# A change to a kernel

A Trainium2 kernel in raw Bass. Each change is traced through the code before it is run; then its result is given, and at the end why.

## The inputs

From the reference program:

~~~python
D_MODEL = 2048
BATCH = 1
SEQ = 256
DEPTH = 2
CHUNK = 64
N_META = 16
N_MIXERS = 2
N_S5_LAYERS = (DEPTH + 1) // 2
N_ATT_LAYERS = DEPTH // 2
EPS = 1e-6
S5_WIDTH = D_MODEL // 2
S5_GROUP = 16
S5_GROUPS = S5_WIDTH // S5_GROUP
S5_STATE = 64
DT_MIN = 1e-3
DT_MAX = 1e-1
HEAD_DIM = 64
N_HEADS = D_MODEL // HEAD_DIM
N_KV = N_HEADS // 8
GQA = N_HEADS // N_KV
Q_WIDTH = N_HEADS * HEAD_DIM
KV_WIDTH = N_KV * HEAD_DIM
WINDOW = 128
WINDOW_CHUNKS = WINDOW // CHUNK
REL_BUCKETS = 32
REL_MAX_DIST = 128
D_FF = 4 * D_MODEL
kernel_name = "hybrid_s5_swa_sink_streaming_trunk"
~~~

The reference program's inputs, by name, type and shape:

~~~text
x: float32 [1, 256, 2048]
meta_tokens: float32 [16, 2048]
norm_mix_gain: float32 [2, 2048]
norm_mlp_gain: float32 [2, 2048]
s5_w_in: float32 [1, 2048, 1024]
s5_log_dt: float32 [1, 64]
s5_a_re: float32 [1, 64, 64]
s5_a_im: float32 [1, 64, 64]
s5_b_re: float32 [1, 64, 64, 16]
s5_b_im: float32 [1, 64, 64, 16]
s5_c_re: float32 [1, 64, 16, 64]
s5_c_im: float32 [1, 64, 16, 64]
s5_d: float32 [1, 1024]
s5_w_glu: float32 [1, 1024, 1024]
s5_b_glu: float32 [1, 1024]
s5_w_out: float32 [1, 1024, 2048]
attn_w_qkv: float32 [1, 2048, 2560]
attn_q_gain: float32 [1, 64]
attn_k_gain: float32 [1, 64]
attn_sinks: float32 [1, 32]
attn_w_o: float32 [1, 2048, 2048]
rel_bias_table: float32 [32, 32]
mlp_w1: float32 [2, 2048, 8192]
mlp_w2: float32 [2, 8192, 2048]
~~~

## The kernel

This version passes the check below. Parts that the changes do not touch are left out, as marked.

~~~python
import math
from contextlib import ExitStack
import numpy as np
import concourse.bass as bass
from concourse import mybir
F32, F32R, I32 = mybir.dt.float32, mybir.dt.float32r, mybir.dt.int32
ACT, ALU, AX = mybir.ActivationFunctionType, mybir.AluOpType, mybir.AxisListType
D, NMETA, SEQ = 2048, 16, 256
L = NMETA + SEQ
KT = D // 128
EPS = 1e-6
WIDTH, GROUPS, GCH, STATE = D // 2, 64, 16, 64
CT = WIDTH // 128
PAIRS = GROUPS // 2
CHUNKS = L // 2
# ... lines 16 to 18 left out
KEYS = 2 * CHUNK + NMETA
MH = NMETA // 2
WIN = slice(MH, MH + 2 * CHUNK)
BLOCK = CHUNK + NMETA
# ... lines 23 to 44 left out
V_GAIN, V_D, V_BGLU, V_QG, V_KG, NVEC = 0, 64, 72, 80, 81, 82
REL0 = L - 1
# ... lines 47 to 67 left out
def trunk(nc, x, meta, g_mix, g_mlp, w_in, log_dt, a_re, a_im, b_re, b_im, c_re, c_im, d_skip,
          w_glu, b_glu, w_out, w_qkv, q_gain, k_gain, sinks, w_o, rel_table, w1, w2,
          consts, onehot, out):
    ctx = ExitStack()
    sems = {}
    def sem(name):
        if name not in sems:
            sems[name] = ctx.enter_context(nc.semaphore(name))
        return sems[name]
    def sb(name, shape, dt=F32):
        return ctx.enter_context(nc.sbuf_tensor(name, shape, dt))
    def at(offset, name, shape, dt=F32):
        with ExitStack() as st:
            if offset:
                st.enter_context(nc.sbuf_tensor(f"below_{name}", [128, offset // 4], F32))
            return st.enter_context(nc.sbuf_tensor(name, shape, dt))
# ... lines 84 to 86 left out
    def twice(table, i):
        return view(table[:, 4 * i:4 * i + 4, :], BOTH)
    def by_pair(t):
        if not isinstance(t, bass.AP):
            t = t[:, :, :]
        return t.rearrange("p k (a c) -> p k a c", a=4)
    def view(ap, dims):
        return bass.AP(ap.tensor, ap.offset, [list(ap.ap[0])] + [list(d) for d in dims])
    with ctx:
        h = sb("h", [128, KT, L])
        raw = sb("raw", [128, RING, 2, 512])
        cst = sb("cst", [128, 6, 128])
        vecs = sb("vecs", [128, NVEC])
        hbglu = sb("hbglu", [128, 8])
        sinkb = sb("sinkb", [128, NH])
        var = sb("var", [128, L])
        rs0 = sb("rs0", [128, L])
        rstd = sb("rstd", [128, L])
# ... lines 105 to 107 left out
        acc = ctx.enter_context(nc.psum_tensor("acc", [128, 8, 512], F32))
        ident, ones, block64 = cst[:, 0, :], cst[:, 1, :], cst[:, 2, :]
        mask2, mask32 = cst[:, 3, :], cst[:, 4, :]
        steps, mask8, mask16 = cst[:, 5, 0:25], cst[:, 5, 32:40], cst[:, 5, 40:56]
        HG, A0, AR, WS = 0, 34816, 52224, 139264
        whi = at(WS, "whi", [128, RING, 2, 512], F32R)
        wlo = at(WS + 16384, "wlo", [128, RING, 2, 512], F32R)
        hg_hi = at(HG, "hg_hi", [128, KT, L], F32R)
        hg_lo = at(HG + 17408, "hg_lo", [128, KT, L], F32R)
        a_hi = at(A0, "a_hi", [128, CT, L], F32R)
        a_lo = at(A0 + 8704, "a_lo", [128, CT, L], F32R)
        rbuf = at(AR, "rbuf", [128, 4, L])
        asq = at(AR + 4352, "asq", [128, 4, L])
        sqb = at(AR + 8704, "sqb", [128, 4, L])
        ssq = at(AR + 13056, "ssq", [128, 4, L])
        hg = at(HG, "hg", [128, KT, L])
        wb = at(HG + 17408, "wb", [128, CT, 2, 2, 128])
        gt = at(HG + 17408, "gt", [128, CT, 2, L], F32R)
        g_hi, g_lo = gt[:, :, 0, :], gt[:, :, 1, :]
        u = at(A0, "u", [128, CT, L])
        rot = at(A0 + 8704, "rot", [128, 2, 4 * CHUNKS])
        angs = at(AR + 69760, "angs", [128, PAIRS, 25])
        ms2 = at(A0 + 11904, "ms2", [128, D // 8])
        angr = at(AR + 61568, "angr", [128, PAIRS, 25])
        ca = at(AR, "ca", [128, 2, 2, CT, 128])
        craw = at(AR, "craw", [128, 2, 4, 128])
        braw = at(AR + 16384, "braw", [PAIRS, 2, 2 * STATE * GCH])
        bp = at(AR + 16384, "bp", [128, 2, 2, PAIRS * 32])
        zc = [at(AR + 16384 + 4352 * k, f"zc{k}", [128, 2, 4 * CHUNKS]) for k in range(2)]
        zs = [at(AR + 25088, "zs0", [128, 2, 4 * CHUNKS]), at(AR + 32768, "zs1", [128, 2, 4 * CHUNKS])]
        tb = at(AR + 29440, "tb", [128, 2, CHUNKS])
        thb = at(AR + 30528, "thb", [128, 2, CHUNKS])
        ghb = at(AR + 31616, "ghb", [128, 2, CHUNKS])
        btmp = at(AR + 32768, "btmp", [128, 2, PAIRS, GCH])
        z = [at(A0 + 13056, "z0", [128, 2, 4 * CHUNKS]), at(AR + 37120, "z1", [128, 2, 4 * CHUNKS])]
        dssq = at(AR + 37120, "dssq", [128, 3, 128])
        biast = at(AR + 38656, "biast", [NH, NREL])
        oh = at(AR + 40000, "oh", [32, NREL])
        tbl = at(AR + 41344, "tbl", [32, NH])
        decay = [at(AR + 41472 + 2176 * k, f"decay{k}", [128, 4 * CHUNKS]) for k in range(2)]
        prow = at(AR + 41472, "prow", [PAIRS, 3, 128])
        dtrow = at(AR + 43008, "dtrow", [PAIRS, 2])
        kd = at(AR + 45824, "kd", [128, 2, CT, 128])
        warm = at(AR + 45824, "warm", [128, 128])
        prm = at(AR + 54016, "prm", [128, 27, PAIRS])
        cc = at(AR + 57472, "cc", [128, 2, PAIRS, GCH])
        cw = [at(AR + 61568 + 4096 * k, f"cw{k}", [128, 2, PAIRS, GCH]) for k in range(2)]
        bc = [at(AR + 73856 + 4096 * k, f"bc{k}", [128, 2, PAIRS, GCH]) for k in range(2)]
        vrow = at(AR + 84368, "vrow", [NVEC, 128])
# ... lines 157 to 163 stand in the diff
        bias_m = at(AR + 34816, "bias_m", [128, 2, NH, NMETA])
        qn = at(AR + 38912, "qn", [128, 4, SEQ])
        kk = at(AR + 43008, "kk", [128, NKV, (NC + 1) * BLOCK + NMETA])
        qmean = at(AR + 49664, "qmean", [128, SEQ])
        nsink = at(AR + 51200, "nsink", [128, NH])
        pnw = at(AR + 53760, "pnw", [128, HEADS, 128])
        pnm = at(AR + 57856, "pnm", [128, HEADS, NMETA])
        ptw = at(AR + 58368, "ptw", [128, HEADS, 128])
        ptm = at(AR + 62464, "ptm", [128, 128])
        small = at(AR + 62976, "small", [128, 18, HEADS])
        qsq = at(AR + 63552, "qsq", [128, 4, SEQ])
        o_sb = at(AR + 67648, "o_sb", [128, KT, SEQ])
        vpad = at(AR + 67648, "vpad", [128, 2, NMETA + CHUNK + SEQ])
        vmd = at(AR + 70336, "vmd", [128, 2, HEADS, NMETA])
        ksq = at(AR, "ksq", [128, 2, L])
        kv_ = at(AR + 2176, "kv_", [128, 2, L])
        ky = at(AR + 4352, "ky", [128, 2, L])
        vw = at(A0, "vw", [128, NC, NKV, HD])
        vm = at(A0 + 4096, "vm", [128, NKV, HEADS, HD])
        kvb = at(A0 + 12288, "kvb", [128, 4, L])
        o_hi = at(HG, "o_hi", [128, KT, SEQ], F32R)
        o_lo = at(HG + 17408, "o_lo", [128, KT, SEQ], F32R)
        hg3 = at(AR + 17408, "hg3", [128, 2, KT, L], F32R)
        hg3_hi, hg3_lo = hg3[:, 0, :, :], hg3[:, 1, :, :]
        gained = [(hg_hi, hg_lo)] * 3 + [(hg3_hi, hg3_lo)]
        def y_of(i):
            return acc[:, 6 + i % 2, 0:L].rearrange("p (r c) -> p r c", r=2)
        out_rows = at(HG, "out_rows", [128, 2, D])
# ... lines 192 to 196 left out
        def load_half(sp, h0, i, src):
            if h0 >= RING:
                sp.wait_ge(sem("lo_split"), half(h0 - RING + 1, i))
            else:
                sp.wait_ge(sem("in_used"), N_IN - RING + h0 + 1)
            sp.dma_start(raw[:, h0 % RING, :, :], src).then_inc(s_raw[h0 % RING], 16)
        def split_hi(act, h0, i=None):
# ... lines 204 to 208 left out
            nc.scalar.activation(whi[:, k, :, :], raw[:, k, :, :], ACT.Copy).then_inc(sem("hi_split"), 1)
# ... lines 210 to 228 left out
        ALLT, REAL = slice(0, L), slice(NMETA, L)
# ... lines 230 to 236 left out
        def norm_act(act, k, g, cols, written):
            act.wait_ge(*written)
            for t in range(4 * g, 4 * g + 4):
                last = nc.scalar.activation(gained[k][0][:, t, cols], h[:, t, cols], ACT.Copy,
                                            scale=vecs[:, V_GAIN + 16 * k + t:V_GAIN + 16 * k + t + 1])
# ... lines 242 to 246 left out
        def norm_dve(dve, k, g, cols):
            dve.wait_ge(sem("hg_hi_ready"), 4 * (k - 1) + g + 1)
            for t in range(4 * g, 4 * g + 4):
                last = nc.vector.scalar_tensor_tensor(
                    out=gained[k][1][:, t, cols], in0=h[:, t, cols],
                    scalar=vecs[:, V_GAIN + 16 * k + t:V_GAIN + 16 * k + t + 1],
# ... lines 253 to 257 left out
        def norm_pe(pe, k, bank, cols):
            n = cols.stop - cols.start
            for g in range(4):
                pe.wait_ge(sem("ssq_ready"), 4 * (k - 1) + g + 1)
                m = nc.tensor.matmul(acc[:, bank, 0:n], ones, ssq[:, g, cols], start=g == 0, stop=g == 3)
# ... lines 263 to 272 left out
        def norm_var_dve(dve, k, cols):
            n = cols.stop - cols.start
            dve.wait_ge(sem("stat_ready"), k + 1)
            nc.vector.tensor_scalar(var[:, cols], acc[:, STAT_BANK[k], 0:n], 1.0 / D, EPS, ALU.mult,
# ... lines 277 to 309 left out
        def mm_wide(pe, h0, bset, kt, first, last):
            pe.wait_ge(sem("lo_split"), h0 + 1)
            k = h0 % RING
            for n in range(4):
                for t in range(2):
                    cols = slice(128 * n, 128 * n + 128)
                    nc.tensor.matmul(acc[:, 4 * bset + n, :], whi[:, k, t, cols], hg3[:, :, kt + t, REAL],
                                     start=first and t == 0, stop=False, skip_group_check=True)
                    m = nc.tensor.matmul(acc[:, 4 * bset + n, 0:SEQ], wlo[:, k, t, cols], hg3_hi[:, kt + t, REAL],
                                         start=False, stop=last and t == 1, skip_group_check=True)
            m.then_inc(sem("half_used"), 1)
        def mlp1_pe(pe, c):
            h0, g0 = H_MLP1 + 32 * c, G_MLP1 + 6 * c
            for g in range(2):
                def ready(j):
                    if c == 0 and g == 0 and j % 2 == 0:
                        pe.wait_ge(sem("hg_ready"), 8 + j // 2 + 1)
                    if c == 0 and g == 0 and j == 6:
                        pe.wait_ge(sem("group_out"), g0)
                        norm_pe(pe, 3, STAT_BANK[3], REAL)
# ... lines 330 to 335 left out
            for kk_, (g, j) in enumerate(W2_ORDER):
                bank = W2_BANK[g]
                if j == 0:
                    pe.wait_ge(sem("group_out"), g0 + 1 + g // 2)
                if j == 0 and c == 0:
                    for tb in range(2):
                        for t in range(4):
                            nc.tensor.matmul(acc[:, bank + tb, 128 * t:128 * t + 128],
                                             h[:, 4 * g + t, NMETA + 128 * tb:NMETA + 128 * tb + 128], ident,
# ... lines 345 to 349 left out
                for t in range(2):
                    for tb in range(2):
                        rows = slice(128 * tb, 128 * tb + 128)
                        for n, (xx, w) in enumerate(((a_hi, whi), (a_lo, whi), (a_hi, wlo))):
                            m = nc.tensor.matmul(acc[:, bank + tb, :], xx[:, 2 * j + t, rows], w[:, k, t, :],
# ... lines 355 to 357 left out
        def mlp_dve(dve, H, G, layer, c, i, cols, last_chunk):
# ... lines 359 to 367 left out
            for j in range(32):
                ends = ENDS[layer].get(j)
                if ends is not None:
# ... lines 371 to 374 left out
                    if ends < 2:
# ... lines 376 to 383 left out
                        nc.vector.scalar_tensor_tensor(
                            out=rbuf[:, :, 0:n], in0=src, scalar=0.0,
                            in1=view(rstd[:, cols], [[0, 4], [1, n]]),
# ... lines 387 to 405 left out
        def bias_load(eng, k):
            bd = bias_dram
            if k < 2:
                eng.dma_start(bias_w[64 * k:64 * k + 64, :, :],
                              bass.AP(bd.tensor, REL0 - 2 * CHUNK + 1,
                                      [[1, 64], [NREL, NH], [1, 128]])).then_inc(sem("bias_landed"), 16)
            else:
                pr, par = (k - 2) // 2, k % 2
                first = REL0 - NMETA - CHUNK * (2 * pr + par + 1) + 1
                eng.dma_start(bias_m[64 * par:64 * par + 64, pr, :, :],
                              bass.AP(bd.tensor, first, [[1, 64], [NREL, NH], [1, NMETA]])).then_inc(sem("bias_landed"), 16)
        def mlp_act(act, H, G, layer, c, i, cols, last_chunk):
            h0, g0 = (H + 32 * c, G + 6 * c) if i is None else (H, G)
            n = cols.stop - cols.start
            for j in range(32):
# ... lines 421 to 430 left out
                if ends in (0, 1):
                    cnt = 16 * layer + ends + (2 * c if i is None else 2 * i)
                    if layer:
# ... lines 434 to 436 left out
                        nc.scalar.activation(rbuf[:, :, 0:n], acc[:, low:low + 4, n:2 * n],
                                             ACT.Copy).then_inc(sem("low_part"), 1)
# ... lines 439 to 443 left out
                    nc.scalar.activation(a_hi[:, 4 * ends:4 * ends + 4, 0:n], asq[:, :, 0:n],
                                         ACT.Copy).then_inc(sem("a_hi_ready"), 1)
# ... lines 446 to 448 left out
        (ARE, AIM, LDT, DT, LRE, LIM, MAG, F1, SH, SN, BRE, NBIM, BIM, FRE, NFIM, FIM, AR2, NAI2, AI2, MAGT, FH, FL,
         T0, T1, T2, T3, T4) = range(27)
        ANGLE_PART = [slice(0, 8), slice(8, PAIRS)]
        def P(k):
            return prm[:, k, :]
        def raw_in(k, cols=256):
            return raw[:, k, :, :].rearrange("p t (a n) -> p (t a) n", n=cols)
        IN_BANK = [0, 1, 6, 7, 0, 1, 0, 1]
        def u_count(i):
            return max(i, 1)
        @block.sync
        def _(sp):
            sp.dma_start(prow[:, 0, :], a_re[0].rearrange("(q g) p -> q (g p)", g=2)).then_inc(sem("par_landed"), 16)
            sp.dma_start(prow[:, 1, :], a_im[0].rearrange("(q g) p -> q (g p)", g=2)).then_inc(sem("par_landed"), 16)
            sp.dma_start(dtrow[:, :], log_dt[0].rearrange("(q g) -> q g", g=2)).then_inc(sem("par_landed"), 16)
            def x_block(b):
                for tb in range(2):
                    sp.dma_start(xs[:, tb, 512 * b:512 * b + 512],
                                 x[0, 128 * tb:128 * tb + 128, 512 * b:512 * b + 512]).then_inc(sem(f"x_landed{b}"), 16)
            def in_weights(k):
                if k < RING:
                    src, dst = w_in[0][512 * k:512 * k + 512, 0:256], raw_in(k)
                else:
                    sp.wait_ge(sem("in_used"), k - RING + 1)
# ... lines 473 to 487 stand in the diff
            for k in range(3, N_IN):
                in_weights(k)
            def stream(h0, w, n_groups, halves, col0=0):
                for g in range(n_groups):
                    for j in range(halves):
                        src = w[256 * j:256 * j + 256, col0 + 512 * g:col0 + 512 * g + 512]
                        load_half(sp, h0 + halves * g + j, None, src.rearrange("(t p) n -> p t n", p=128))
            def stream_mlp(H, layer):
                with sp.Fori(0, 8) as c:
                    for g in range(2):
                        for j in range(8):
                            src = w1[layer, 256 * j:256 * j + 256, bass.ds(c * 1024 + 512 * g, 512)]
                            load_half(sp, H + 8 * g + j, c, src.rearrange("(t p) n -> p t n", p=128))
                    for k, (g, j) in enumerate(W2_ORDER if layer else [(g, j) for g in range(4) for j in range(4)]):
                        src = w2[layer, bass.ds(c * 1024 + 256 * j, 256), 512 * g:512 * g + 512]
                        load_half(sp, H + 16 + k, c, src.rearrange("(t p) n -> p t n", p=128))
            stream(H_GLU, w_glu[0], 2, 4)
            stream(H_OUT, w_out[0], 4, 4)
            stream_mlp(H_MLP0, 0)
            stream(H_QKV, w_qkv[0], 1, 8, D)
            stream(H_QKV + 8, w_qkv[0], 4, 8)
            for k, (g, j) in enumerate(WO_ORDER):
                src = w_o[0, 256 * j:256 * j + 256, 512 * g:512 * g + 512]
                load_half(sp, H_WO + k, None, src.rearrange("(t p) n -> p t n", p=128))
            stream_mlp(H_MLP1, 1)
            for g in range(4):
                sp.wait_ge(sem("group_out"), G_MLP1 + 44 + g + 1)
                sp.dma_start(out[0].rearrange("(b p) n -> p b n", p=128)[:, :, 512 * g:512 * g + 512],
                             out_rows[:, :, 512 * g:512 * g + 512]).then_inc(sem("out_landed"), 16)
            sp.wait_ge(sem("out_landed"), 4 * 16)
        @block.tensor
        def _(pe):
            tr = nc.tensor.transpose
            def warm_up(n):
                for _ in range(n):
                    nc.tensor.matmul(acc[:, 0, 0:128], warm[:, :], warm[:, :], start=True, stop=True)
            pe.wait_ge(sem("warm_ready"), 1)
            warm_up(4)
            pe.wait_ge(sem("ident_landed"), 16)
            pe.wait_ge(sem("dt_spread"), 1)
            for k in range(3):
                m = tr(acc[:, 6, PAIRS * k:PAIRS * (k + 1)], prow[:, k, :], ident[0:PAIRS, 0:PAIRS])
            m.then_inc(sem("par_tr"), 1)
# ... lines 531 to 549 stand in the diff
                for c in range(GCH):
                    m = tr(acc[:, 6 + part, PAIRS * c:PAIRS * (c + 1)], braw[:, part, c::GCH],
                           ident[0:PAIRS, 0:PAIRS])
                m.then_inc(sem("b_tr"), 1)
            def c_turn(part):
                pe.wait_ge(sem(f"c_landed{part}"), 16 * 8)
                pe.wait_ge(sem("x_out"), 8)
                for t in range(4):
# ... lines 558 to 563 stand in the diff
                    m = nc.tensor.matmul(acc[:, IN_BANK[n], 0:L], raw_in(k)[:, t, 128 * n:128 * n + 128],
                                         hg[:, 4 * k + t, :], start=k == 0 and t == 0, stop=k == 3 and t == 3)
                if n:
                    m.then_inc(sem("in_used"), 1)
            def in_half(k):
                i = k // 2
                if k == 4:
                    pe.wait_ge(sem("bc_ready"), 1)
                if k == 8:
                    pe.wait_ge(sem("kd_ready"), 1)
                if k in (12, 14):
                    pe.wait_ge(sem("u_out"), u_count(i - 2))
                pe.wait_ge(s_raw[k % RING], 16 * (k // RING + 1))
                for t in range(8):
                    m = nc.tensor.matmul(acc[:, IN_BANK[i], 0:L], raw_in(k % RING, 128)[:, t, :],
# ... lines 579 to 608 stand in the diff
            pe.wait_ge(sem("ssqc_ready"), 1)
            pe.wait_ge(sem("steps_landed"), 16)
            nc.tensor.matmul(acc[0:NMETA, 2, 0:2], mask16, ssqc[:, 4:6], start=True,
                             stop=True).then_inc(sem("meta_ssq"), 1)
            in_first(3, 1)
            in_half(4)
            def wb_turn(k):
                if k == 0:
                    pe.wait_ge(sem("sums_made"), 1)
                if k == 1:
                    pe.wait_ge(sem("rstd_out"), 1)
                    pe.wait_ge(sem("cc_out"), 2)
                if k >= 2:
                    pe.wait_ge(sem("wb_ready"), k - 1)
                pe.wait_ge(sem("bp_ready"), k // 2 + 1)
                for i in range(CT):
                    m = tr(acc[:, 2 + 2 * (k % 2) + i // 4, 128 * (i % 4):128 * (i % 4) + 128],
                           bp[:, k // 2, k % 2, 128 * i:128 * i + 128], ident)
                m.then_inc(sem("wb_tr"), 1)
            wb_turn(0)
            pe.wait_ge(sem("ones_made"), 1)
            pe.wait_ge(sem("dssq_ready"), 1)
            pe.wait_ge(sem("cc_out"), 1)
            for tb in range(2):
                nc.tensor.matmul(acc[:, 4, NMETA + 128 * tb:NMETA + 128 * tb + 128], ones, dssq[:, tb, :],
                                 start=True, stop=True, skip_group_check=True)
            nc.tensor.matmul(acc[:, 4, 0:NMETA], ones[0:NMETA, :], dssq[0:NMETA, 2, 0:NMETA], start=True, stop=True,
# ... lines 636 to 670 left out
            def s5_out(i):
                bank = 6 + i % 2
# ... lines 673 to 678 left out
                for r, power, s in ((0, 0, 0), (1, 1, 0), (1, 0, 1)):
                    nc.tensor.matmul(acc[:, bank, CHUNKS * r:CHUNKS * (r + 1)], kd[:, power, i, :],
# ... lines 681 to 685 left out
                for r in range(2):
                    for part, zz, k in ((0, zc, 0), (1, zc, 1), (1, zs, 0), (0, zs, 1)):
                        for a in range(4):
                            m = nc.tensor.matmul(
                                acc[32 * a:32 * a + 32, bank, CHUNKS * r + 1:CHUNKS * (r + 1)],
# ... lines 691 to 693 left out
            def glu_part(j, n0):
# ... lines 695 to 699 left out
                for n in range(n0, n0 + 2):
                    for t in range(2):
                        for p, (w, xx) in enumerate(((whi, g_hi), (whi, g_lo), (wlo, g_hi))):
                            m = nc.tensor.matmul(acc[:, n, 0:L], w[:, k, t, 128 * n:128 * n + 128], xx[:, 2 * j + t, :],
# ... lines 704 to 738 left out
            def kv_stats():
# ... lines 740 to 742 left out
                pe.wait_ge(sem("cst_landed"), 16)
                for t in range(2):
                    nc.tensor.matmul(acc[:, t, 0:L], block64, ksq[:, t, :], start=True, stop=True)
                    for c in range(NC):
                        tr(acc[:, 2 + t, 128 * c:128 * c + 128],
                           vpad[:, t, NMETA + CHUNK * c:NMETA + CHUNK * c + 128], ident)
                    m = tr(acc[:, t, 384:512], vmd[:, t, :, :].rearrange("p a b -> p (a b)"), ident)
# ... lines 750 to 758 left out
            def q_turn(n):
                pe.wait_ge(sem("q_mean"), n + 1)
                for pr in range(2):
                    m = tr(acc[:, 2, SEQ + 128 * pr:SEQ + 128 * pr + 128], qmean[:, 128 * pr:128 * pr + 128], ident)
                m.then_inc(sem("q_turned"), 1)
            def scores(s):
# ... lines 765 to 771 left out
                for t in range(4):
                    for par in range(2):
                        rows = slice(64 * par, 64 * par + 64)
                        bank, col = (4 + par, KEYS * t) if t < 3 else (6 + par, 2 * KEYS)
                        for cp in range(2):
                            c = 2 * pr + cp
                            keys = kk[rows, n, BLOCK * c:BLOCK * c + 2 * (BLOCK + MH)]
                            m = nc.tensor.matmul(
                                acc[64 * cp:64 * cp + 64, bank, col:col + KEYS].rearrange("p (b k) -> p b k", b=2),
# ... lines 781 to 784 left out
            def turn_probs(s):
# ... lines 786 to 791 left out
                for hh in range(HEADS):
                    tr(acc[:, 2 + hh // 4, 128 * (hh % 4):128 * (hh % 4) + 128], pnw[:, hh, :], ident)
                tr(acc[:, 6, 0:128], pnm[:, :, :].rearrange("p a b -> p (a b)"),
                   ident).then_inc(sem("t_ready"), 1)
# ... lines 796 to 826 left out
            for g in range(5):
# ... lines 828 to 848 left out
                for j in range(8):
# ... lines 850 to 855 left out
                    mm_half(pe, H_QKV + 8 * g + j, None, 4 if g == 1 else 0, hg_hi, hg_lo, 2 * j, REAL, j == 0, j == 7, True,
# ... lines 857 to 864 left out
                    if g == 0:
                        pe.wait_ge(sem("group_out"), G_WO)
                    if g == 1:
                        pe.wait_ge(sem("s_read"), 8)
                    if g == 2:
                        pe.wait_ge(sem("group_out"), G_WO + 1)
                if k == 0:
                    pe.wait_ge(sem("o_first"), 1)
                elif g == 0 and (j == 1 or j % 2 == 0):
                    pe.wait_ge(sem("o_ready"), j // 2 + 1)
                mm_half(pe, H_WO + k, None, WO_BANK[g], o_hi, o_lo, 2 * j, slice(0, SEQ), j == 0, j == 7, True,
                        (lambda: q_stat(3)) if k == 0 else None)
                if k < 8:
                    attend(3, k)
            for c in range(8):
                mlp1_pe(pe, c)
        @block.scalar
        def _(act):
            act.dma_start(cst[:, 0, :], consts[:, 0:128]).then_inc(sem("ident_landed"), 16)
            act.dma_start(vrow[0:KT, :], g_mix[0].rearrange("(a b) -> a b", b=128)).then_inc(sem("gain_landed"), 16)
            act.dma_start(cst[:, 5, 0:56], consts[:, 640:696]).then_inc(sem("steps_landed"), 16)
            act.wait_ge(sem("gain_tr"), 1)
            nc.scalar.activation(vecs[:, 0:KT], acc[:, 7, 0:KT], ACT.Copy).then_inc(sem("gain_out"), 1)
            act.wait_ge(sem("gain_out"), 1)
            def x_unit(n):
# ... lines 890 to 899 stand in the diff
                nc.scalar.activation(dst_half, src, ACT.Sin, scale=SIN_FULL / 2).then_inc(sem(done), 1)
            def spread(dst, src, ready, n, done):
                act.wait_ge(sem(ready), n)
                for g in range(2):
                    ps = slice(64 * g, 64 * g + 64)
                    op = nc.scalar.activation(dst[ps, :, :].rearrange("p k (q g c) -> p k q g c", g=2, c=GCH)[:, :, :, g, :],
                                              src[ps, :, :, :], ACT.Copy)
                op.then_inc(sem(done), 1)
            x_unit(0)
            x_unit(1)
            turns(P(F1), P(SH), P(SN), "turn_ready", "turn_sines")
            def squares(part):
                act.wait_ge(sem("sums_zero"), 1)
                for b in range(2):
                    cols = slice(1024 * part, 1024 * part + 1024)
                    op = nc.scalar.activation(xs[:, b, cols], xs[:, b, cols], ACT.Square,
# ... lines 916 to 929 stand in the diff
            squares(1).then_inc(sem("ssqc_ready"), 1)
            for part in range(2):
                act.wait_ge(sem("c_tr"), part + 1)
                nc.scalar.activation(cc[:, part, :, :], acc[:, 4 + part, :].rearrange("p (q c) -> p q c", c=GCH),
                                     ACT.Copy, scale=(1.0, -1.0)[part]).then_inc(sem("cc_out"), 1)
            act.wait_ge(sem("bp_zero"), 1)
            spread(bp[:, 0, :, :], bc[0], "bc_ready", 1, "bp_ready")
            act.wait_ge(sem("bp_zero"), 2)
            spread(bp[:, 1, :, :], bc[1], "bc_ready", 2, "bp_ready")
            act.wait_ge(sem("roots_ready"), 1)
            for b in range(2):
                nc.scalar.activation(dssq[:, b, :], ident, ACT.Copy, scale=roots[:, 1, b:b + 1])
            nc.scalar.activation(dssq[0:NMETA, 2, 0:NMETA], ident[0:NMETA, 0:NMETA], ACT.Copy,
                                 scale=roots[0:NMETA, 1, 2:3]).then_inc(sem("dssq_ready"), 1)
            def decays(i):
                if i == 0:
                    act.wait_ge(sem("ones_made"), 1)
                    act.wait_ge(sem("decay_zero"), 1)
                    act.wait_ge(sem("square_ready"), 1)
                if i >= 2:
                    act.wait_ge(sem("scan_ready"), i - 1)
                for a in range(4):
                    op = nc.scalar.activation(decay[i % 2][:, CHUNKS * a + 1:CHUNKS * (a + 1)], view(ones[:, 0:1], [[0, CHUNKS - 1]]), ACT.Copy,
                                              scale=prm[:, MAGT, 4 * i + a:4 * i + a + 1])
# ... lines 954 to 963 left out
            def wb_out(k):
                act.wait_ge(sem("wb_tr"), k + 1)
                b = 2 + 2 * (k % 2)
                nc.scalar.activation(wb[:, :, k // 2, k % 2, :],
                                     acc[:, b:b + 2, :].rearrange("p b (t n) -> p (b t) n", t=4),
                                     ACT.Copy).then_inc(sem("wb_ready"), 1)
            def responses_out():
                act.wait_ge(sem("kd_tr"), 1)
                act.wait_ge(sem("steps_landed"), 16)
                for g in range(2):
                    for q in range(4):
                        op = nc.scalar.activation(kd[:, :, :, 32 * q + 16 * g:32 * q + 16 * g + 16],
                                                  acc[:, 0:2, :].rearrange("p k (i q c) -> p k i q c", i=CT, c=GCH)[:, :, :, q, :],
                                                  ACT.Copy, scale=mask8[:, 2 * q + g:2 * q + g + 1])
# ... lines 978 to 992 left out
            for i in range(CT):
# ... lines 994 to 1007 left out
                nc.scalar.activation(view(g_hi[:, i, :], BY_CHUNK), ghb[:, :, :], ACT.Copy, scale=0.5).then_inc(sem("g_hi_ready"), 1)
# ... lines 1009 to 1011 left out
            for j in range(8):
                if j % 4 == 3:
# ... lines 1014 to 1017 left out
                    for n in range(4):
                        op = nc.scalar.activation(rbuf[:, n, :], acc[:, 4 * ((G_GLU + g) % 2) + n, 0:L], ACT.Tanh,
# ... lines 1020 to 1022 left out
                    for q in range(2):
                        act.wait_ge(*((sem("group_out"), G_GLU + g + 1) if q else (sem("gate_out"), g + 1)))
                        nc.scalar.activation(a_hi[:, 4 * g + 2 * q:4 * g + 2 * q + 2, :], rbuf[:, 2 * q:2 * q + 2, :], ACT.Copy,
# ... lines 1026 to 1056 left out
            def turned(s):
                act.wait_ge(sem("t_ready"), s + 1)
                nc.scalar.activation(ptw[:, :, :].rearrange("p h (c q) -> p (h c) q", q=CHUNK)[:, :, ::-1],
                                     acc[:, 2:4, :].rearrange("p b (t q) -> p (b t) q", q=CHUNK), ACT.Copy)
                nc.scalar.activation(ptm[:, :].rearrange("p (c q) -> p c q", q=CHUNK)[:, :, ::-1],
                                     acc[:, 6, 0:128].rearrange("p (c q) -> p c q", q=CHUNK),
                                     ACT.Copy).then_inc(sem("pt_ready"), 1)
            def out_rows(s):
                n, pr = s // 2, s % 2
                act.wait_ge(sem("o_made"), s + 1)
                nc.scalar.activation(o_sb[:, 4 * n:4 * n + 4, 128 * pr:128 * pr + 128],
                                     acc[:, 7, :].rearrange("p (t q) -> p t q", t=4), ACT.Copy).then_inc(sem("o_out"), 1)
            def out_hi(n):
                act.wait_ge(sem("o_out"), 2 * n + 2)
                if n == 0:
                    act.wait_ge(sem("half_used"), H_WO)
                    nc.scalar.activation(o_hi[:, 0:2, :], o_sb[:, 0:2, :], ACT.Copy).then_inc(sem("o_hi_first"), 1)
                rows = (slice(None), slice(4 * n if n else 2, 4 * n + 4))
                nc.scalar.activation(o_hi[rows], o_sb[rows], ACT.Copy).then_inc(sem("o_hi_ready"), 1)
            def attend(n, j):
                if j == 1:
                    exps(2 * n)
                if j == 4:
                    turned(2 * n)
                    exps(2 * n + 1)
                if j == 6:
                    out_rows(2 * n)
                    turned(2 * n + 1)
# ... lines 1085 to 1107 left out
            for j in range(32):
# ... lines 1109 to 1114 left out
                if j in WO_ENDS:
                    norm_act(act, 3, WO_ENDS[j], REAL, (sem("group_out"), G_WO + WO_ENDS[j] + 1))
            mlp_act(act, H_MLP1, G_MLP1, 1, 0, None, REAL, False)
            with act.Fori(1, 7) as c:
                mlp_act(act, H_MLP1, G_MLP1, 1, None, c, REAL, False)
            mlp_act(act, H_MLP1, G_MLP1, 1, 7, None, REAL, True)
        @block.gpsimd
        def _(pool):
# ... lines 1123 to 1139 left out
            pool.dma_start(sinkb[:, :], bass.AP(sinks.tensor, sinks.offset, [[0, 128], [1, NH]])).then_inc(sem("sink_landed"), 16)
# ... lines 1141 to 1165 left out
            for s in range(8):
# ... lines 1167 to 1171 left out
                tt(pnw[:, 0:4, :], e[:, :, WIN], view(rd, [[1, 4], [0, 128]]), ALU.mult)
                tt(pnm[:, 0:4, :].rearrange("p h (b k) -> p h b k", b=2), view(e, META_ENDS), view(rd, [[1, 4], [0, 2], [0, MH]]),
                   ALU.mult).then_inc(sem("p_ready"), 1)
        @block.vector
        def _(dve):
# ... lines 1177 to 1186 left out
            v.tensor_copy(prow[:, 2, :].rearrange("q (g p) -> q g p", g=2),
                          view(dtrow[:, :], [[1, 2], [0, STATE]])).then_inc(sem("dt_spread"), 1)
# ... lines 1189 to 1221 left out
            def params_2():
# ... lines 1223 to 1225 left out
                n_ = view(steps, [[0, PAIRS], [1, 25]])
# ... lines 1227 to 1246 left out
                a = step(tt(angs[:, :, :], view(P(FH), wide), n_, ALU.mult))
# ... lines 1248 to 1258 left out
                a = step(tt(angr[:, :, :], view(P(FL), wide), n_, ALU.mult))
# ... lines 1260 to 1305 left out
            def scale(dst, src, swapped, re, im, sign, done):
                f_re = view(P(re), [[0, 2], [1, PAIRS], [0, GCH]])
                f_im = view(P(im - 1), [[PAIRS, 2], [1, PAIRS], [0, GCH]]) if sign < 0 \
                    else view(P(im), [[-PAIRS, 2], [1, PAIRS], [0, GCH]])
# ... lines 1310 to 1312 left out
            def angle_sums(k):
                q = ANGLE_PART[k]
                n = q.stop - q.start
                tt(cosb[:, q, :].rearrange("p q (a b) -> p q a b", b=8),
                   view(angs[:, q, :], [[25, n], [1, 17], [0, 8]]),
                   view(angs[:, q, 17:18], [[25, n], [0, 17], [1, 8]]), ALU.add).then_inc(sem("angle_sum"), 1)
# ... lines 1319 to 1321 left out
                stt(out=flat, in0=flat, scalar=1.0, in1=flat, op0=ALU.is_ge, op1=ALU.subtract).then_inc(sem("angle_ready"), 1)
            def u_out(i):
                n = 1 if i else 2
                dve.wait_ge(sem("in_used"), 4 + 2 * (u_count(i) - 1))
                b = IN_BANK[i]
                tt(u[:, i:i + n, :], acc[:, b:b + n, 0:L], view(rstd[:, :], [[0, n], [1, L]]),
                   ALU.mult).then_inc(sem("u_out"), 1)
            def add_skip():
                dve.wait_ge(sem("kd_ready"), 1)
                for i in range(CT):
                    op = stt(out=kd[:, 0, i, :], in0=ident, scalar=vecs[:, V_D + i:V_D + i + 1], in1=kd[:, 0, i, :],
                             op0=ALU.mult, op1=ALU.add)
                op.then_inc(sem("kd_sum"), 1)
            def token_roots():
                y, vr, t = roots[:, 1, :], roots[:, 2, :], roots[:, 3, :]
                dve.wait_ge(sem("ssqc_ready"), 1)
                tt(roots[:, 0, 0:2], ssqc[:, 0:2], ssqc[:, 2:4], ALU.add)
                dve.wait_ge(sem("meta_ssq"), 1)
                v.tensor_copy(roots[0:NMETA, 0, 2:3], acc[0:NMETA, 2, 0:1]).then_inc(sem("sums_made"), 1)
                dve.wait_ge(sem("sums_made"), 1)
                link(ts(vr, roots[:, 0, :], 1.0 / D, EPS, ALU.mult, ALU.add))
                link(ts(t.bitcast(I32), vr.bitcast(I32), 1, None, ALU.logical_shift_right))
                link(ts(y.bitcast(I32), t.bitcast(I32), -1.0, float(0x5F3759DF), ALU.mult, ALU.add))
                for _ in range(3):
                    newton(y, vr, t)
# ... lines 1347 to 1353 stand in the diff
                  view(acc[:, 7, :], [[-512, 2], [1, PAIRS], [PAIRS, GCH]]), FRE, FIM, -1, "bc_ready")
            dve.wait_ge(sem("bc_ready"), 1)
            scale(bc[1], *both(bc[0]), BRE, BIM, -1, "bc_ready")
            params_3()
            angle_sums(0)
            angle_wrap(0)
            angle_sums(1)
            token_roots()
            dve.wait_ge(sem("cc_out"), 2)
            scale(cw[0], *both(cc), BRE, BIM, 1, "cw_ready")
            dve.wait_ge(sem("stat_ready"), 1)
            v.tensor_copy(rstd[:, :], acc[:, 4, 0:L]).then_inc(sem("rstd_out"), 1)
            dve.wait_ge(sem("rstd_out"), 1)
            u_out(0)
            angle_wrap(1)
            dve.wait_ge(sem("cw_ready"), 1)
            scale(cw[1], *both(cc), AR2, AI2, 1, "cw_ready")
            dve.wait_ge(sem("start_out"), 2)
            ts(hbglu[:, :], vecs[:, V_BGLU:V_BGLU + 8], 0.5, None, ALU.mult)
            link(stt(out=vecs[:, V_KG:V_KG + 1], in0=vecs[:, V_QG:V_QG + 1], scalar=HD ** -0.5,
                     in1=vecs[:, V_KG:V_KG + 1], op0=ALU.mult, op1=ALU.mult))
            dve.wait_ge(sem("cos_ready"), 1)
            def rotate_in(i):
                zz = z[i % 2]
                vin = view(acc[:, 2:6, 0:2 * CHUNKS], [[CHUNKS, 2], [512, 4], [1, CHUNKS]])
# ... lines 1379 to 1423 left out
            def s5_low(i):
                dve.wait_ge(sem("g_hi_ready"), i + 1)
                stt(out=view(g_lo[:, i, :], BY_CHUNK), in0=ghb[:, :, :], scalar=0.5, in1=view(g_hi[:, i, :], BY_CHUNK),
# ... lines 1427 to 1500 left out
            def read_scores(s, half_):
                p, root = s_sb[s % 2], small[:, 12 + s % 2, :]
                if half_ == 0:
# ... lines 1504 to 1506 left out
                    link(tt(p[:, 0:4, :].rearrange("p (t b) k -> p b t k", b=2),
                            acc[:, 4:6, 0:2 * KEYS].rearrange("p b (t k) -> p b t k", k=KEYS),
                            view(root, [[1, 2], [2, 2], [0, KEYS]]), ALU.mult))
                else:
                    tt(p[:, 4:8, :], acc[:, 4:8, 2 * KEYS:3 * KEYS],
                       view(root[:, 4:8], [[1, 4], [0, KEYS]]), ALU.mult).then_inc(sem("s_read"), 1)
            def softmax_max(s, half_):
# ... lines 1514 to 1520 left out
                ends = view(p, META_ENDS)
# ... lines 1522 to 1529 left out
            def softmax_den(s, half_):
# ... lines 1531 to 1535 left out
                if half_:
# ... lines 1537 to 1540 left out
                    tt(pnw[:, hs, :], e[:, :, WIN], view(rd, [[1, 4], [0, 128]]), ALU.mult)
                    tt(pnm[:, hs, :].rearrange("p h (b k) -> p h b k", b=2), view(e, META_ENDS),
                       view(rd, [[1, 4], [0, 2], [0, MH]]), ALU.mult).then_inc(sem("p_high_ready"), 1)
# ... lines 1544 to 1572 left out
            for j in range(40):
# ... lines 1574 to 1576 left out
                if j % 8 == 7:
                    dve.wait_ge(sem("half_used"), H_QKV + j + 1)
                    b = 4 * ((G_QKV + g) % 2)
                    if g == 0:
                        tt(kvb[:, :, :], acc[:, b:b + 4, 0:L], view(rstd[:, :], [[0, 4], [1, L]]),
# ... lines 1582 to 1584 left out
                        v.tensor_copy(vpad[:, :, 0:NMETA], kvb[:, 2:4, 0:NMETA])
                        v.tensor_copy(vpad[:, :, NMETA + CHUNK:], kvb[:, 2:4, NMETA:])
                        v.tensor_copy(vmd[:, :, :, :], view(kvb[:, 2:4, 0:NMETA], [[L, 2], [0, HEADS], [1, NMETA]])
                                      ).then_inc(sem("v_spread"), 1)
                    else:
# ... lines 1590 to 1592 left out
                        tt(qn[:, :, :].rearrange("p t (c q) -> p (t c) q", q=CHUNK)[:, :, ::-1],
                           acc[:, FIRST_Q:FIRST_Q + 2, :].rearrange("p b (c q) -> p (b c) q", q=CHUNK),
                           view(rstd[:, REAL], [[0, 4], [1, SEQ]]), ALU.mult).then_inc(sem("group_out"), 1)
# ... lines 1596 to 1606 left out
                if j == 9:
                    dve.wait_ge(sem("kv_stat"), 1)
                    ts(kv_[:, :, :], acc[:, 0:2, 0:L], EPS, None, ALU.add).then_inc(sem("kv_mean"), 1)
                    v.tensor_copy(vw[:, :, :, :].rearrange("p c (t n) d -> p t c (n d)", t=2),
                                  acc[:, 2:4, :].rearrange("p t (c e) -> p t c e", c=NC))
                    for t in range(2):
                        op = tt(vm[:, 2 * t:2 * t + 2, :, :], view(acc[:, t, 384:512], [[HD, 2], [0, HEADS], [1, HD]]),
                                view(mask8, [[0, 2], [1, HEADS], [0, HD]]), ALU.mult)
                    op.then_inc(sem("kv_read"), 1)
                if j == 10:
                    dve.wait_ge(sem("k_root"), 1)
                    newton(ky[:, :, :], kv_[:, :, :], ksq[:, :, :])
                    for n in range(NKV):
                        ps = slice(64 * (n % 2), 64 * (n % 2) + 64)
                        gain = vecs[ps, V_KG:V_KG + 1]
                        blocks = kk[ps, n, 0:(NC + 1) * BLOCK].rearrange("p (c k) -> p c k", k=BLOCK)
                        stt(out=blocks[:, 1:, MH:MH + CHUNK],
                            in0=kvb[ps, n // 2, NMETA:].rearrange("p (c k) -> p c k", k=CHUNK), scalar=gain,
                            in1=ky[ps, n // 2, NMETA:].rearrange("p (c k) -> p c k", k=CHUNK), op0=ALU.mult, op1=ALU.mult)
                        for end, m0 in ((0, 0), (MH + CHUNK, MH)):
                            op = stt(out=blocks[:, :, end:end + MH],
                                     in0=view(kvb[ps, n // 2, m0:m0 + MH], [[0, NC + 1], [1, MH]]), scalar=gain,
                                     in1=view(ky[ps, n // 2, m0:m0 + MH], [[0, NC + 1], [1, MH]]),
# ... lines 1630 to 1634 left out
            for j in range(32):
                if j in WO_ENDS:
                    g = WO_ENDS[j]
                    dve.wait_ge(sem("half_used"), H_WO + j + 1)
                    dst = h[:, 4 * g:4 * g + 4, REAL]
# ... lines 1640 to 1652 left out
                if j in WO_ENDS:
                    norm_dve(dve, 3, WO_ENDS[j], REAL)
            mlp_dve(dve, H_MLP1, G_MLP1, 1, 0, None, REAL, False)
            with dve.Fori(1, 7) as c:
                mlp_dve(dve, H_MLP1, G_MLP1, 1, None, c, REAL, False)
            mlp_dve(dve, H_MLP1, G_MLP1, 1, 7, None, REAL, True)
# ... lines 1659 to 1661 left out
def kernel(**inputs):
# ... lines 1663 to 1665 left out
    consts, onehot = shape_constants()
    arrays, args = {}, []
    for name, a in [(n, inputs[n]) for n in _INS] + [("consts", consts), ("onehot", onehot)]:
# ... lines 1669 to 1671 left out
    args.append(nc.dram_tensor("out", (1, SEQ, D), F32, kind="ExternalOutput").ap())
# ... lines 1673 to 1675 left out
~~~

## The check

Each version is built for the chip and then run in the instruction-level simulator with its race detector on. The run must end, and the outputs must be finite and agree with the reference within bounds. A version can fail by a data race, a semaphore race, a deadlock, NaN or inf, wrong values, a read of memory that it has not written, or a refusal by the build. The simulator fills memory that was never written with NaN and refuses most reads of bytes that still belong to an earlier tile.

## Change 1, to the kernel above

~~~diff
--- before.py
+++ after.py
@@ -157,7 +157,6 @@
         cosb = at(WS - 2048, "cosb", [128, PAIRS, CHUNKS])
         sinb = at(WS - 2048 + 17408, "sinb", [128, PAIRS, CHUNKS])
         xs = at(HG + 17408, "xs", [128, 2, D])
-        ms = at(A0, "ms", [NMETA, D])
         s_sb = [at(AR + 4608 * k, f"s_sb{k}", [128, HEADS, KEYS]) for k in range(2)]
         e_sb = [at(AR + 9216 + 4608 * k, f"e_sb{k}", [128, HEADS, KEYS]) for k in range(2)]
         bias_w = at(AR + 18432, "bias_w", [128, NH, 128])
@@ -473,15 +472,14 @@
                     src = w_in[0][1024 * (k % 2):1024 * (k % 2) + 1024, 64 * (k - k % 2):64 * (k - k % 2) + 128]
                     dst = raw_in(k % RING, 128)
                 sp.dma_start(dst, src.rearrange("(t p) n -> p t n", p=128)).then_inc(s_raw[k % RING], 16)
-            sp.dma_start(ms[:, :], meta).then_inc(sem("ms_landed"), 16)
+            sp.dma_start(ms2[:, :], bass.AP(meta.tensor, meta.offset,
+                                            [[D // 8, 8], [D, NMETA], [1, D // 8]])).then_inc(sem("ms2_landed"), 16)
             x_block(0)
             in_weights(0)
             x_block(1)
             for part, b in enumerate((b_re, b_im)):
                 sp.dma_start(braw[:, part, :], b[0].rearrange("(q g) p c -> q (g p c)", g=2)).then_inc(sem("b_landed"), 16)
             in_weights(1)
-            sp.dma_start(ms2[:, :], bass.AP(meta.tensor, meta.offset,
-                                            [[D // 8, 8], [D, NMETA], [1, D // 8]])).then_inc(sem("ms2_landed"), 16)
             x_block(2)
             in_weights(2)
             x_block(3)
@@ -531,19 +529,21 @@
             pe.wait_ge(sem("gain_landed"), 16)
             tr(acc[:, 7, 0:KT], vrow[0:KT, :], ident[0:KT, 0:KT]).then_inc(sem("gain_tr"), 1)
             def x_unit(n):
-                if n == 0:
-                    pe.wait_ge(sem("ms_landed"), 16)
                 if n % 2 == 0:
                     pe.wait_ge(sem(f"x_landed{n // 2}"), 32)
                 if n >= 2:
                     pe.wait_ge(sem("x_out"), n - 1)
                 for t in range(2):
                     k, bank = 2 * n + t, 2 + 2 * (n % 2) + t
-                    tr(acc[:, bank, 0:NMETA], ms[:, 128 * k:128 * k + 128], ident[0:NMETA, 0:NMETA])
                     for tb in range(2):
                         m = tr(acc[:, bank, NMETA + 128 * tb:NMETA + 128 * tb + 128],
                                xs[:, tb, 128 * k:128 * k + 128], ident)
                 m.then_inc(sem("x_tr"), 1)
+            def meta_turn():
+                pe.wait_ge(sem("ms2_landed"), 16)
+                for t in range(2):
+                    m = tr(acc[:, 7, 128 + 128 * t:256 + 128 * t], ms2[:, 128 * t:128 * t + 128], ident)
+                m.then_inc(sem("meta_tr"), 1)
             def b_turn(part):
                 pe.wait_ge(sem("b_landed"), 32)
                 pe.wait_ge(sem("start_out"), part + 1)
@@ -558,6 +558,8 @@
                     m = tr(acc[:, 4 + part, 128 * t:128 * t + 128], craw[:, part, t, :], ident)
                 m.then_inc(sem("c_tr"), 1)
             def in_first(k, n):
+                if k == 0 and n == 0:
+                    pe.wait_ge(sem("meta_out"), 1)
                 pe.wait_ge(sem("hg0_ready"), 2 * k + 2)
                 pe.wait_ge(s_raw[k], 16)
                 for t in range(4):
@@ -579,30 +581,32 @@
                                          hg[:, 8 * (k % 2) + t, :], start=k % 2 == 0 and t == 0, stop=k % 2 == 1 and t == 7)
                 m.then_inc(sem("in_used"), 1)
             warm_up(6)
+            meta_turn()
             x_unit(0)
             x_unit(1)
             warm_up(6)
             in_first(0, 0)
-            in_first(0, 1)
             x_unit(2)
-            x_unit(3)
             pe.wait_ge(sem("vec_landed"), 16 * 9)
             pe.wait_ge(sem("par_out"), 1)
             tr(acc[:, 6, 0:NVEC], vrow[:, :], ident[0:NVEC, 0:NVEC]).then_inc(sem("start_tr"), 1)
             pe.wait_ge(sem("bias_in_landed"), 32)
             pe.wait_ge(sem("gain_out"), 1)
+            pe.wait_ge(sem("meta_out"), 2)
             nc.tensor.matmul(acc[0:NH, 7, 0:NREL], tbl[:, :], oh[:, :], start=True,
                              stop=True).then_inc(sem("start_tr"), 1)
+            in_first(0, 1)
+            b_turn(0)
+            x_unit(3)
             in_first(1, 0)
-            b_turn(0)
             b_turn(1)
+            in_first(1, 1)
             x_unit(4)
-            in_first(1, 1)
             x_unit(5)
+            in_first(2, 0)
             x_unit(6)
-            in_first(2, 0)
+            in_first(2, 1)
             x_unit(7)
-            in_first(2, 1)
             c_turn(0)
             c_turn(1)
             in_first(3, 0)
@@ -890,10 +894,10 @@
                 act.wait_ge(sem("x_tr"), n + 1)
                 b = 2 + 2 * (n % 2)
                 for t in range(2):
-                    op = nc.scalar.activation(hg[:, 2 * n + t, :], acc[:, b + t, 0:L], ACT.Copy,
+                    op = nc.scalar.activation(hg[:, 2 * n + t, REAL], acc[:, b + t, REAL], ACT.Copy,
                                               scale=vecs[:, 2 * n + t:2 * n + t + 1])
                 op.then_inc(sem("hg0_ready"), 1)
-                nc.scalar.activation(h[:, 2 * n:2 * n + 2, :], acc[:, b:b + 2, 0:L], ACT.Copy).then_inc(sem("x_out"), 1)
+                nc.scalar.activation(h[:, 2 * n:2 * n + 2, REAL], acc[:, b:b + 2, REAL], ACT.Copy).then_inc(sem("x_out"), 1)
             def turns(src, dst_half, dst_full, ready, done):
                 act.wait_ge(sem(ready), 1)
                 nc.scalar.activation(dst_full, src, ACT.Sin, scale=SIN_FULL)
@@ -916,14 +920,14 @@
                                               accum_out=ssqc[:, 2 * part + b:2 * part + b + 1])
                 return op
             x_unit(2)
-            x_unit(3)
             act.wait_ge(sem("start_tr"), 1)
             nc.scalar.activation(vecs[:, KT:], acc[:, 6, KT:NVEC], ACT.Copy).then_inc(sem("start_out"), 1)
             act.wait_ge(sem("start_tr"), 2)
             nc.scalar.activation(biast[:, :], acc[0:NH, 7, 0:NREL], ACT.Copy).then_inc(sem("start_out"), 1)
+            act.dma_start(cst[:, 2, :], consts[:, 256:384]).then_inc(sem("cst_landed"), 16)
+            x_unit(3)
             squares(0)
-            act.dma_start(cst[:, 2, :], consts[:, 256:384]).then_inc(sem("cst_landed"), 16)
-            act.wait_ge(sem("ms2_landed"), 16)
+            act.wait_ge(sem("meta_tr"), 1)
             nc.scalar.activation(ms2[:, :], ms2[:, :], ACT.Square, accum_out=ssqc[:, 4:5])
             for n in range(4, 8):
                 x_unit(n)
@@ -1347,7 +1351,16 @@
                 ts(y, y, 1.0, None, ALU.mult).then_inc(sem("roots_ready"), 1)
             def both(t):
                 return t[:, :, :, :], t[:, ::-1, :, :]
+            def meta_columns():
+                turned = acc[:, 7, 128:384].rearrange("p (t b n) -> p b t n", t=2, b=8)
+                dve.wait_ge(sem("gain_out"), 1)
+                dve.wait_ge(sem("meta_tr"), 1)
+                tt(hg[:, :, 0:NMETA].rearrange("p (b t) n -> p b t n", t=2), turned,
+                   view(vecs[:, 0:KT], [[2, 8], [1, 2], [0, NMETA]]), ALU.mult).then_inc(sem("meta_out"), 1)
+                v.tensor_copy(h[:, :, 0:NMETA].rearrange("p (b t) n -> p b t n", t=2),
+                              turned).then_inc(sem("meta_out"), 1)
             params_1()
+            meta_columns()
             params_2()
             dve.wait_ge(sem("b_tr"), 2)
             scale(bc[0], acc[:, 6:8, :].rearrange("p k (c q) -> p k q c", c=GCH),
~~~

### Trace

1. Hunks in order.
 - Buffers: `ms` at A0 is dropped.
 - Sync queue: the `ms` load is dropped and the `ms2` load moves to the front, with semaphore `ms2_landed`.
 - PE `x_unit`: no meta transpose and no `ms_landed` wait. New `meta_turn` writes bank 7, columns 128:384, and increments `meta_tr`.
 - PE `in_first(0,0)` waits `meta_out` 1.
 - PE order: `meta_turn` is added, the bias matmul waits `meta_out` 2, and `in_first`, `b_turn` and `x_unit` are reordered.
 - ACT `x_unit` copies only REAL columns. `x_unit(3)` and the `cst` DMA move, and the `ms2` square waits `meta_tr`.
 - DVE: new `meta_columns` after `params_1()` reads bank 7, writes `hg` and `h` columns 0:16, and increments `meta_out` twice.

2. Does the data land where the old form put it? The `ms2` load pattern `[[D // 8, 8], [D, NMETA], [1, D // 8]]` makes partition 16b+n hold meta[n, 256b : 256b+256]. `meta_turn` with t puts ms2[16b+n, 128t+p] at acc[p, 7, 128+128t+16b+n], which is meta[n, 256b+128t+p]. That is feature tile 2b+t. `turned` splits 256 columns as (t=2, b=8, n=16) and reorders to b, t, n. The destination `"p (b t) n -> p b t n"` gives tile 2b+t. First: b=0,t=0 is tile 0. Middle: b=3,t=1 is tile 7, source column 128+128+48=304. Last: b=7,t=1 is tile 15, column 368..383. The gain view `[[2, 8], [1, 2], [0, NMETA]]` reads vecs[2b+t]. Values agree.

3. Are the operands legal? The transposes take [128,128] fp32 from SBUF with a 128 identity and write 512 bytes inside one 2 KiB bank. `tt` has one PSUM input and one SBUF input, and the Trainium skill's PSUM page permits VectorE one PSUM tensor input. Three free dimensions already occur in `angle_sums`. All accesses are fp32.

4. Are the bytes of `ms2` safe? It spans A0+11904 to A0+12928. `u` ends at A0+8704 and `z0` starts at A0+13056, while `rot` (8704 to 13056) covers it as before. ACT squares it in place, but only after `act.wait_ge(sem("meta_tr"), 1)`. That increment is on the last transpose, and PE matmuls complete in program order. PE itself waited `ms2_landed` 16, one DMA, full count. The lines that first write `rot` are left out; the square still lies in front of `ssqc_ready`, as before.

5. Who writes meta columns before each read? `in_first(0,0)` reads `hg[:, 0..3, :]` over all L, and `meta_out` 1 follows the whole `hg` write for all 16 tiles. Later `in_first` and `in_half` are behind it on PE. For `h`, the second increment is waited by PE before the bias matmul, which leads to `start_tr` 2, then `start_out` 2, then `dve.wait_ge(sem("start_out"), 2)`. Later readers of `h` follow that chain.
 - `hg0_ready` and `x_out` cover REAL columns, which `x_unit` transposes fully: 16:144 and 144:272. ACT reads no unwritten PSUM column.

6. Bank 7 one access at a time. The gain transpose writes columns 0:16; ACT reads them into `vecs` and increments `gain_out`. The next PE user is `meta_turn` at 128:384, after `warm_up(6)`, waiting only `ms2_landed`. Is that write ordered after ACT's read? No printed PE wait between them gives it; `gain_out` comes later on PE. The bytes are disjoint and fp32 columns do not overlap. Clearing written-bits leaves data intact. The Trainium skill's PSUM page, however, says simultaneous access by two engines to one bank and quadrant raises a collision even at disjoint columns, and advises guarding by bank. So a bank-level exposure exists. ACT's read is short and starts on `gain_tr`, while PE first runs six fp32 matmuls, so actual overlap is unlikely. It stays open as a risk, because spacing by time is not an order.
 - DVE reads bank 7 after `meta_tr` and `gain_out`, so it collides with neither party. The bias matmul, overlapping 128:384, waits both `gain_out` 1 and `meta_out` 2. `b_turn(1)` waits `start_out` 2. These close.

7. Deadlock? PE to `in_first(0,0)`: `meta_turn`, `x_unit(0)` and `x_unit(1)` need only loads. ACT then completes `x_unit(0)`, `x_unit(1)` and `turns`. `params_1` has left-out lines; its visible partners `par_tr` and `turn_sines` are produced without `in_first`. Then DVE releases `meta_out`.
 - PE `x_unit(2)` waits `x_out` 1. `start_tr` 1 and 2 come next, and ACT yields `start_out` 1 and 2 before its own `x_unit(3)`.
 - PE `b_turn(0)` waits `start_out` 1, then `x_unit(3)` waits `x_out` 2. `in_first(1,0)` waits `hg0_ready` 4, from ACT `x_unit(3)`, whose `x_tr` 4 is already issued.
 - `in_first(1,1)`, then `x_unit(4)` waits `x_out` 3. `in_first(2,0)` and `(2,1)` wait `hg0_ready` 6, from units 4 and 5. `x_unit(7)` waits `x_out` 6. `c_turn` waits 8, after all units. No cycle.
 - `in_used` comes later for k=0, but the loads waiting on it follow every x block and `b` load on the queue.

8. Does `squares(0)` clobber `xs` early? It squares columns 0:1024. Tiles 0 to 7 are turned by units 0 to 3, and ACT's `x_unit(3)` waits `x_tr` 4 before it. The moved square stays behind it.

9. Accumulation groups: bank 0 takes (0,0),(1,0),(2,0),(3,0) and bank 1 the n=1 calls. The reordering keeps k increasing in each, and `warm_up` in bank 0 ends before the first start. `b_turn(0)` in bank 6 is ready because `start_out` 1 follows ACT's read of it. The `cst[:, 2, :]` load moved earlier writes a slice with its own wait, `cst_landed`, before its use.

10. Weighing. Values, waits and queue order close. The riskiest new access is the `meta_turn` write to bank 7 beside ACT's gain read. Disjoint columns keep the bytes apart, and the warm-up and load make overlap improbable, but only a bank-granular ordering check would object. The other new reads close through `pe.wait_ge(sem("meta_out"), 1)` and `pe.wait_ge(sem("meta_out"), 2)`. The forecast is a pass, with a bank conflict as the main alternative.

Verdict before the run: it passes the check (chance of passing: 68 in 100).

### Result

The version failed with a data race.

~~~text
PsumBankConflict: PSUM bank conflict (core 0): PE WRITE(acc) and the earlier Activation READ(acc) both use PSUM bank 7, partitions 0-31, and nothing orders them: the earlier instruction is Activation instruction #4 and engine PE is only synchronized with Activation instructions through #0.
Prior Instruction I-14952 : ACT Activation wait:S[gain_tr]>=1 out=[dt.float32@vecs_set:[[82, 128], [1, 16]]] in=[dt.float32@acc_set+3584:[[4096, 128], [1, 16]], 0, 1, 0] func=ActivationFunctionType.Copy  update:S[gain_out]++1
Current Instruction I-866 :  PE Matmult wait:S[ms2_landed]>=16 out=[dt.float32@acc_set+3712:[[4096, 128], [1, 128]]] in=[dt.float32@cst_set:[[768, 128], [1, 128]], dt.float32@ms2_set:[[256, 128], [1, 128]]] start_tensor_calc=True stop_tensor_calc=True is_transpose=True tile_size=(128, 128) tile_position=(0, 0) 
~~~

## Trying a fix

Step 6 found this and left it open: ACT's `gain_out` copy, Activation instruction #4, reads bank 7, while `meta_turn`'s first transpose writes it after only `ms2_landed` 16, with PE synchronized through Activation #0. `meta_turn` must wait for `gain_out` 1 before its first write.

~~~diff
--- before.py
+++ after.py
@@ -541,4 +541,5 @@
                 m.then_inc(sem("x_tr"), 1)
             def meta_turn():
+                pe.wait_ge(sem("gain_out"), 1)
                 pe.wait_ge(sem("ms2_landed"), 16)
                 for t in range(2):
~~~

The increment of `gain_out` is on the reading activation itself, so every write of `meta_turn` now follows it. ACT needs only `gain_tr` for that copy, already issued on PE, so no cycle arises and no count changes. The next PE writes to bank 7, the bias matmul and `b_turn(1)`, wait for `meta_out` 2 and `start_out` 2. The remaining risk is a second fault behind this one, in the reordered `h`, `hg` or bank accesses or in left-out lines. Chance of passing: 85 in 100.

The patched version passed the check.

The pass confirms that waiting for `gain_out` before `meta_turn` cures the fault and exposes no second fault in the check; it says nothing of a chip, where the patched version was not run. The wait sits on the reader's own increment, so it is a real order. It holds `meta_turn`, and the PE work queued behind it, until ACT's gain copy has completed. The printed bank 7 lines show no other place to mend.

## Why change 1 failed

The deciding rule is in the Trainium skill's PSUM page: two engines are kept apart by bank and quadrant, not by address. Before the change, PE's next write to the bank after the gain transpose was the bias matmul, behind its own wait for the gain copy.

A chip could be harmed too: by that page, a real overlap raises `PSUM_COLLISION` and mostly gives the reader wrong data, here the gains in `vecs`.

The trace in hindsight. Step 6 wrote "No printed PE wait between them gives it", then kept this as a risk because overlap in time was "unlikely". Step 10 forecast a pass because "only a bank-granular ordering check would object". The check is of that kind: a missing order was enough, whatever the likely timing. Step 10's "Values, waits and queue order close" was false for the same reason: no wait or queue order put this write after ACT's read. The PE sequence `tr(acc[:, 7, 0:KT], ...)`, `warm_up(6)`, `meta_turn()`, set beside the later `pe.wait_ge(sem("gain_out"), 1)`, settled it before the run.

Step 4 notes that PE waited for the full count of `ms2_landed`, which is true and covers the loaded data only; it says nothing of the bank. Step 7's finding of no cycle is consistent with the pass of the patched version, whose added wait closes none either.

To carry over. When a change adds a PE write to a PSUM bank and quadrant that another engine may still be accessing, find a wait, or a chain of waits, that puts the write after that access completes, even when the columns are disjoint; matmuls or loads that merely take time between them are not an order.
